# A change to a kernel

A Trainium2 kernel in raw Bass. Each change is traced through the code before it is run; then its result is given, and at the end why.

## The inputs

From the reference program:

~~~python
D_MODEL = 1024
BATCH = 1
SEQ = 512
DEPTH = 2
GRID_W = 64
CTX_LEN = 256
D_MIX = D_MODEL
GROUP_W = D_MIX // 4
HEAD_DIM = 64
NA_HEADS = GROUP_W // HEAD_DIM
NA_WIN_ROWS = 8
NA_WIN_COLS = 16
CONV_CH = GROUP_W
CONV_K = 31
GQA_Q_HEADS = GROUP_W // HEAD_DIM
GQA_KV_HEADS = GQA_Q_HEADS // 2
DIFF_HEADS = 4
DIFF_QK_DIM = GROUP_W // (2 * DIFF_HEADS)
DIFF_V_DIM = 2 * DIFF_QK_DIM
N_EXPERTS = 16
D_EXPERT = D_MODEL
EC_CAPACITY_FACTOR = 2
Q_BLOCK = 128
ROPE_BASE = 10000.0
EPS = 1e-6
IN_SPLITS = (
    NA_HEADS * HEAD_DIM, NA_HEADS * HEAD_DIM, NA_HEADS * HEAD_DIM,
    2 * CONV_CH,
    GQA_Q_HEADS * HEAD_DIM, GQA_KV_HEADS * HEAD_DIM, GQA_KV_HEADS * HEAD_DIM,
    2 * DIFF_HEADS * DIFF_QK_DIM, 2 * DIFF_HEADS * DIFF_QK_DIM, DIFF_HEADS * DIFF_V_DIM,
)
D_IN = sum(IN_SPLITS)
IN_OFFSETS = tuple(int(v) for v in np.cumsum(IN_SPLITS)[:-1])
kernel_name = "hybrid_parallel_group_diffusion_block"
~~~

The reference program's inputs, by name, type and shape:

~~~text
x: float32 [1, 512, 1024]
c: float32 [1, 1024]
ctx: float32 [1, 256, 1024]
c_ctx: float32 [1024]
norm1_g: float32 [2, 1024]
w_mod: float32 [2, 1024, 6144]
b_mod: float32 [2, 6144]
w_in: float32 [2, 1024, 2560]
na_rpb: float32 [2, 4, 15, 31]
conv_dw_w: float32 [2, 31, 256]
conv_dw_b: float32 [2, 256]
conv_ln_g: float32 [2, 256]
conv_ln_b: float32 [2, 256]
conv_pw_w: float32 [2, 256, 256]
conv_pw_b: float32 [2, 256]
gqa_qn_g: float32 [2, 64]
gqa_kn_g: float32 [2, 64]
diff_lq1: float32 [2, 32]
diff_lk1: float32 [2, 32]
diff_lq2: float32 [2, 32]
diff_lk2: float32 [2, 32]
diff_norm_g: float32 [2, 64]
w_out: float32 [2, 1024, 1024]
norm2_g: float32 [2, 1024]
w_router: float32 [2, 1024, 16]
w_gate: float32 [2, 16, 1024, 1024]
w_up: float32 [2, 16, 1024, 1024]
w_down: float32 [2, 16, 1024, 1024]
final_g: float32 [1024]
~~~

## The kernel

This version passes the check below. Parts that the changes do not touch are left out, as marked.

~~~python
from contextlib import ExitStack
import math
import numpy as np
import concourse.bass as bass
from concourse import mybir
F32 = mybir.dt.float32
I32 = mybir.dt.int32
U32 = mybir.dt.uint32
ALU = mybir.AluOpType
ACT = mybir.ActivationFunctionType
AX = mybir.AxisListType
P = 128
D = 1024
KD = D // P
LAT, CTX = 512, 256
TOK = LAT + CTX
TL, TC = LAT // P, CTX // P
LAYERS = 2
# ... lines 19 to 24 left out
E = 16
# ... lines 26 to 28 left out
BLK = 512
MOD_BLOCKS = 6 * D // BLK
IN_BLOCKS = 5
OUT_BLOCKS = D // BLK
PAIRS = E // 2
# ... lines 34 to 67 left out
N_EX, N_PT = 8, 2
PT_AT = WORK_AT
EX_AT = PT_AT + N_PT * 2 * TOK
# ... lines 71 to 73 left out
XT_AT = 4 * D
# ... lines 75 to 92 left out
def program(nc, a, out):
    ctx = ExitStack()
    with ctx:
        def sb(name, shape):
            return ctx.enter_context(nc.sbuf_tensor(name, shape, F32))
# ... lines 98 to 106 left out
        mod = sb("mod", [P, LAYERS, 48, 2])
# ... lines 108 to 113 left out
        rows_l = ctx.enter_context(nc.sbuf_tensor("rows_l", [P, PAIRS], I32))
        rows_c = ctx.enter_context(nc.sbuf_tensor("rows_c", [64, PAIRS], I32))
        add_l = ctx.enter_context(nc.sbuf_tensor("add_l", [64, E], I32))
# ... lines 117 to 122 stand in the diff
        def view(at, *shape, parts=P):
            n = int(np.prod(shape))
            v = arena[0:parts, at:at + n]
            if len(shape) == 2:
                v = v.rearrange("p (a b) -> p a b", b=shape[1])
            if len(shape) == 3:
                v = v.rearrange("p (a b c) -> p a b c", b=shape[1], c=shape[2])
            return v
        def sm(l, name):
            lo, hi = SMALL[name]
            return small[:, l, lo:hi]
        def cst(name, parts=P):
# ... lines 135 to 140 stand in the diff
        val = view(V_AT, 6, 640)
        acc, th, z = view(ACC_AT, 2, ACCW), view(TH_AT, 2, TOK), view(Z_AT, 2, ZW)
        a_raw = arena[:, ACC_AT:ACC_AT + 2 * TOK].rearrange("p (a b) -> p a b", b=TOK)
        tab = view(TAB_AT, 4, LAT)
        tmp = [view(TA_AT, TOK), view(TB_AT, TOK), view(TH_AT, TOK)]
        conv_y = view(Z_AT, 2, TOK)
        hn_tmp = [tmp[0], tmp[1], view(ACC_AT, TOK)]
        rope_tmp = [view(ACC_AT + TOK + i * LAT, LAT) for i in range(2)]
        ex = view(EX_AT, N_EX, TOK)
# ... lines 150 to 158 left out
        slot_l, gate_l, gate_c = view(SLOT_AT, PAIRS), view(SLOT_AT + 8, E), view(SLOT_AT + 24, PAIRS)
        slot_c = view(SLOT_AT + 32, PAIRS)
        iota_of = (view(XT_AT, LAT), iota)
        s_of = (view(XT_AT + LAT, LAT), s_lat)
        s_ctx, yc = view(XC_AT, CTX), view(EX_AT + 3 * TOK, D)
        y_two = u[:, :, :].rearrange("p k t -> p (k t)")[:, 4 * D:6 * D].rearrange("p (e d) -> p e d", d=D)
# ... lines 165 to 170 stand in the diff
        lg = view(LG_AT, 6, E)
        rank_t = view(SLOT_AT + 64, 64, parts=E).bitcast(U32)
        HE_L = (HE_AT, NINTH_AT + KD * BLK)
        he_of = [[view(HE_L[l] + i * KD * 64, KD, 64) for i in range(3 - l)] for l in range(LAYERS)]
        h_tok_of = [[view(at_ + i * 512, 512) for i in range(3 - l)] for l, at_ in enumerate((HTOK_AT, YL_AT))]
        xe_of = [[view(XE_AT + i * KD * 192, KD, 192) for i in range(2)], [view(HE_L[1] + 2 * KD * 64, KD, P)] * 2]
        assert HE_L[1] + 2 * KD * 64 + KD * P <= YL_AT
# ... lines 178 to 189 stand in the diff
                SINCE[n] = n_
                sig[n, 0] = sig[n, 1] = ctx.enter_context(nc.semaphore(n))
        def since(n, l):
            return l * SINCE[n]
        per_layer = "tap e_clear u_st e_s e_g e_xmm e_xev e_gu e_tanh e_h e_dn e_y e_sc e_acc self".split()
# ... lines 195 to 201 left out
        def parts_of(l, second=False):
            both = [(0, LAT, 0), (LAT, CTX, 1)]
            return both[:1] if (l and second) else both
        IN_ORDER = (1, 2, 0, 3, 4)
        MOD_C = MOD_BLOCKS
        STREAM = [("mod", m) for m in range(4)] + [("in", 0, 0)] + [("mod", m) for m in (4, 5)]
        STREAM += [("in", 0, 1)] + [("mod", m) for m in (6, 7)] + [("in", 0, b) for b in (2, 3, 4)]
# ... lines 209 to 215 stand in the diff
            for key in STREAMS[l]:
                at[key] = n_at
                n_at += 1
            at["exp", l] = n_at
            n_at += 12 * PAIRS
        LAST_7 = at["exp", 0] + max(j for j, s in enumerate(EXP_SLOTS[0]) if s == 7)
# ... lines 222 to 247 left out
        P_STEPS = [("blk", 0), v[0], v[1], ("mod", 4), v[2], ("pick", 4), v[3], ("mod", 5), v[4], ("pick", 5), v[5],
# ... lines 249 to 291 left out
        for l in range(LAYERS):
            at_l = Attention()
            at_l.base = dict(totals)
            tiles = [("lat", t) for t in range(TL)] + [("ctx", t) for t in range(TC if l == 0 else 0)]
# ... lines 296 to 327 left out
        def bias_table(l):
            return slots[slot_of[at["bias", l]]].rearrange("p k n -> p (k n)")[:, 0:4 * BIAS_DR * GRID_W]
# ... lines 330 to 332 left out
            q, j, _ = f
            return pair_at(q) + 4.0 / 9.0 * j
# ... lines 335 to 340 stand in the diff
            sp.dma_start(cond[:], a["cond"]).then_inc(sig["loaded"], 16)
            sp.dma_start(const[:], a["const"]).then_inc(sig["loaded"], 16)
# ... lines 343 to 356 left out
            for l in range(LAYERS):
# ... lines 358 to 368 left out
                for j in range(12 * PAIRS):
# ... lines 370 to 376 left out
                    elif j < 10 and s == 6:
                        sp.wait_ge(sig["u_st", l], 16 * (TL + (TC if l == 0 else 0)))
                    elif j < 10 and s in (7, 9):
                        sp.wait_ge(sig["ut_ev", l], since("ut_ev", l) + 2 * (TL + (TC if l == 0 else 0)))
                    fill(at["exp", l] + j, a["w_exp"][l, j // 12, j % 12])
            for k in range(KD):
                sp.wait_ge(sig["fin_out"], k + 1)
# ... lines 384 to 386 left out
        def _(pe):
# ... lines 388 to 396 left out
            def pay():
                while owed:
# ... lines 399 to 405 stand in the diff
                elif m >= 4:
                    pe.wait_ge(sig["mod_ev"], m - 1)
                for k in range(KD):
                    for c in range(2):
                        g = 2 * c + k % 2
                        mm = pe.matmul(ps[32 * g:32 * g + 32, bank, 0:256], cond_w[:, k, :],
                                       w[:, k, 256 * c:256 * c + 256], start=k < 2, stop=k >= KD - 2,
                                       tile_position=(0, 32 * g))
                mm.then_inc(sig["mod_mm"], 1)
                pay()
                owed.append((at["mod", m], sig["mod_mm"], m + 1))
            def mod_pick(m, bank, tok, c0=256):
                pe.wait_ge(sig["mod_cp"], m + 1)
                for x in range(2):
                    mm = pe.matmul(ps[:, bank, c0 + 4 * x:c0 + 4 + 4 * x], tok[:, P * x:P * x + P], cst("pick"),
                                   start=True, stop=True)
                mm.then_inc(sig["mod_pk"], 1)
            def modulation(ms):
                for m in ms:
                    mod_products(m, mod_bank(m))
                    if m > ms[0]:
# ... lines 427 to 451 stand in the diff
                for step in P_STEPS:
                    what = step[0]
                    if what == "blk":
# ... lines 455 to 458 left out
                        if blk == 0:
                            pe.wait_ge(sig["n1_root", l], since("n1_root", l) + 1)
                    elif what == "t":
                        kind, _, ct, _ = T_TILES[step[1]]
                        if nt >= 2:
                            pe.wait_ge(sig["t_ev", l], since("t_ev", l) + nt - 1)
# ... lines 465 to 555 left out
                if l == 0:
                    pe.wait_ge(sig["mod_ev"], MOD_LATE[0])
                at_l, s, s0 = A[l], at_sem, A[l].base
                steps = [(p - 0.57, "scores", p) for p in range(len(at_l.pairs))]
# ... lines 560 to 566 stand in the diff
                        qt, kt, rows, _ = sources(kind, g)
                        if i:
                            pe.wait_ge(s["s_max"], s0["units"] + 2 * i)
# ... lines 570 to 586 left out
                    elif what == "turn":
                        q, j, _ = at_l.fills[i]
                        h0, (where, _), _ = at_l.quads[q]
                        if i >= 4:
# ... lines 591 to 596 stand in the diff
                        for x, y in enumerate(blocks_):
                            p, e = at_l.heads[h0 + y // n]
                            mm = pe.transpose(ps[:, 3 + i % 4, P * x:P * x + P],
                                              ex[:, (2 * p + e) % N_EX, P * (y % n):P * (y % n) + P], cst("ident"))
                        mm.then_inc(s["t_mm"], 1)
                    elif what == "values":
# ... lines 603 to 609 left out
                        for x, kt in enumerate(ktiles):
                            for e in range(2):
                                p, y = at_l.heads[h0 + e]
                                v0 = sources(*at_l.pairs[p][:2])[3][y]
                                c0 = P * (len(ktiles) * e + x)
                                mm = pe.matmul(ps[64 * e:64 * e + 64, 7, 0:P], val[:, kt, v0:v0 + HD], pt[:, i % N_PT, c0:c0 + P],
# ... lines 616 to 624 stand in the diff
                if l == 0:
                    pe.wait_ge(sig["mod_ev"], MOD_N[0])
                for i in range(2):
                    pe.wait_ge(sig["dn_sq", l], since("dn_sq", l) + i + 1)
                    for t0, n, c in wp:
                        mm = pe.matmul(ps[:, 2 * i + c, 0:n], cst("ones_h"), ex[:, i, t0:t0 + n], start=True, stop=True)
# ... lines 631 to 638 left out
                for i in range(KD):
# ... lines 640 to 650 left out
                    pay()
                    if ct == 3:
# ... lines 653 to 665 stand in the diff
                        mod_products(m, 4 + m % 2)
                    pay()
                    for m in MOD_N:
                        mod_pick(m, 4 + m % 2, MOD_TOK["out"][m % 2])
                nt = TL + (TC if l == 0 else 0)
# ... lines 671 to 683 left out
                mm.then_inc(sig["r_mm", l], 1)
                pe.wait_ge(sig["o_ev", l], since("o_ev", l) + 8)
                if l == 0:
                    pe.wait_ge(sig["mod_ev"], MOD_R[0])
                for x in range(2 * nt):
                    if x == UT_FIRST:
                        pe.wait_ge(sig["r_aff", l], since("r_aff", l) + 1)
                        for t in range(nt):
                            mm = pe.transpose(ps[0:E, t // 4, P * (t % 4):P * (t % 4) + P], lg[:, t, :], cst("ident"))
                        mm.then_inc(sig["r_tr", l], 1)
# ... lines 694 to 771 left out
                pe.wait_ge(sig["mod_ev"], 2 * MOD_BLOCKS)
                for pp in range(PAIRS // 2):
                    for half_p in range(2):
                        buf, pair = half_p, 2 * pp + half_p
                        pe.wait_ge(sig["e_xev", l], pp * 8 + (half_p + 1) * 4)
# ... lines 777 to 784 left out
                        def transpose_h(i):
                            pe.wait_ge(sig["e_h", l], pp * (2 * NI) + NI * half_p + i + 1)
# ... lines 787 to 789 left out
                        def scatter(part):
                            if part == 0:
                                pe.wait_ge(sig["e_s", l], pp * 2 + half_p + 1)
                                pe.wait_ge(sig["e_xev", l], min(pair + 2, PAIRS) * 4)
                            pe.wait_ge(sig["e_y", l], DN * pair + DN // 2 * (part + 1))
                            for dt in range(4 * part, 4 * part + 4):
# ... lines 796 to 804 stand in the diff
                            for e in range(2):
                                n = n0 + 2 * x + e
                                w.append(ready(n))
                                if both and x == 0:
                                    pe.wait_ge(sig["e_y", l], pp * (2 * DN) + (DN * half_p + 4 + e))
# ... lines 810 to 815 left out
                            if both:
                                if x == 0:
                                    pe.wait_ge(sig["e_y", l], pp * (2 * DN) + (DN * half_p + 6))
# ... lines 819 to 822 left out
                        for dh in range(2):
                            w = []
                            for i in range(NI):
# ... lines 826 to 839 left out
                                if dn == 1:
                                    for ii in range(1, NI):
                                        transpose_h(ii)
                                    if not both:
                                        pe.wait_ge(sig["e_acc", l], (pp * 2 + half_p) * 8)
# ... lines 845 to 858 left out
                if both:
                    pe.wait_ge(sig["e_s", l], 1)
                    pe.wait_ge(sig["e_y", l], DN * PAIRS + DN // 2)
                    for dt in range(KD):
                        if dt == KD // 2:
                            pe.wait_ge(sig["e_y", l], DN * (PAIRS + 1))
                        pe.wait_ge(sig["e_acc", l], FILLS - 1 + dt)
# ... lines 866 to 875 stand in the diff
            act.activation(cond_t[:], cond[:], ACT.Tanh, scale=0.5).then_inc(sig["cond_tanh"], 1)
            def mod_copy(m, bank, tok):
                act.wait_ge(sig["mod_mm"], m + 1)
# ... lines 879 to 884 stand in the diff
                        if k >= 3:
                            act.wait_ge(sig["n2_add", l], since("n2_add", l) + k - 2)
                        act.activation(ex[:, k % 2 if k else 3, 0:t1], h[:, k, 0:t1], ACT.Square).then_inc(sig["n2_sq", l], 1)
                        continue
                    if k >= 2:
                        act.wait_ge(sig["n1_mm", l], since("n1_mm", l) + k - 1)
                    if l:
                        act.wait_ge(sig["e_acc", l - 1], FILLS + k + 1)
                    act.activation(ex[:, k % 2, 0:t1], h[:, k, 0:t1], ACT.Square).then_inc(sig["n1_sq", l], 1)
                if which == "n2":
# ... lines 895 to 901 stand in the diff
                if which == "n2" and l == 0:
                    for m in MOD_N:
                        mod_copy(m, 4 + m % 2, MOD_TOK["out"][m % 2])
                sh = 0 if which == "n1" else 24
                for t0, n, c in parts:
                    for k in range(KD):
# ... lines 908 to 913 stand in the diff
                    act.wait_ge(sig["lam_dot"], 2 * LAYERS)
                    act.activation(lam[:, 0:4], lam[:, 0:4], ACT.Exp).then_inc(sig["lam_exp"], 1)
                norm("n1", l, parts_of(l))
                act.wait_ge(sig["n1_u", l], since("n1_u", l) + 2 * KD)
                nt = nv = 0
                pc = parts_of(0)[:2 - l]
                wc = pc[-1][0] + pc[-1][1]
                for step in P_STEPS:
                    what = step[0]
                    if what == "t":
# ... lines 924 to 926 left out
                        act.wait_ge(sig["t_mm", l], since("t_mm", l) + nt + 1)
# ... lines 928 to 949 left out
                    elif what == "c_var":
                        act.wait_ge(sig["c_var", l], since("c_var", l) + 1)
                        act.activation(tmp[2][:, 0:wc], bank2(6, wc), ACT.Sqrt,
                                       bias=cst("eps")).then_inc(sig["c_root", l], 1)
# ... lines 954 to 960 left out
                    elif what == "c_pw":
                        co = step[1]
                        act.wait_ge(sig["c_pw", l], since("c_pw", l) + co + 1)
                        act.activation(conv_y[:, co, 0:wc], bank2(6, wc), ACT.Identity, scale=0.5,
                                       bias=sm(l, "pw_b")[:, co:co + 1]).then_inc(sig["c_out", l], 1)
                    elif what == "hn_sq":
                        i = step[1]
                        wd = t_width(l, HN[i][1])
                        act.activation(hn_tmp[i][:, 0:wd], qk[:, HN[i][0], 0:wd], ACT.Square).then_inc(sig["hn_sq", l], 1)
                    elif what == "hn":
# ... lines 971 to 973 left out
                        act.activation(hn_tmp[i][:, 0:wd], bank2(HN_BANK[i], wd), ACT.Sqrt,
                                       bias=cst("eps")).then_inc(sig["hn_root", l], 1)
# ... lines 976 to 980 left out
                last.then_inc(sig["c_y", l], 1)
                at_l, s, s0 = A[l], at_sem, A[l].base
# ... lines 983 to 990 stand in the diff
                                       bias=negmax[:, i % 16:i % 16 + 1],
                                       accum_out=sums[:, i % 16:i % 16 + 1]).then_inc(s["s_exp"], 1)
                    elif what == "turned":
# ... lines 994 to 1007 left out
                for i in range(2):
                    act.activation(ex[:, i, 0:wc], u[:, 6 + i, 0:wc], ACT.Square).then_inc(sig["dn_sq", l], 1)
                for i in range(2):
                    act.wait_ge(sig["dn_mm", l], since("dn_mm", l) + i + 1)
                    act.activation(ex[:, i, 0:wc], bank2(2 * i, wc), ACT.Sqrt, bias=cst("eps")).then_inc(sig["dn_root", l], 1)
                act.wait_ge(sig["dn_done", l], since("dn_done", l) + 2)
                norm("n2", l, parts_of(l, True))
                nt = TL + (TC if l == 0 else 0)
                act.wait_ge(sig["r_cp", l], since("r_cp", l) + 1)
                act.activation(lg[:, 0:nt, :], lg[:, 0:nt, :], ACT.Exp).then_inc(sig["r_exp", l], 1)
                for x in range(2 * nt):
                    if x == UT_FIRST:
                        act.wait_ge(sig["r_tr", l], since("r_tr", l) + 1)
# ... lines 1021 to 1050 left out
                for pp in range(PAIRS // 2):
                    for half_p in range(2):
# ... lines 1053 to 1065 left out
                        def take_y(dh, i):
                            act.wait_ge(sig["e_dn", l], pp * (2 * DN) + DN * half_p + (DN // 2) * dh + i + 1)
                            final = both and 2 * pp + half_p + 1 == PAIRS
# ... lines 1069 to 1104 left out
                        more = 2 * pp + half_p + 1 < PAIRS
                        if more:
                            take_gather(1 - half_p, pp * 2 + half_p + 1, range(2))
                        for i in range(1, NI):
                            take_y(0, i)
                        if more:
# ... lines 1111 to 1123 stand in the diff
            def link(ins, key):
                selfs[key] = selfs.get(key, 0) + 1
                ins.then_inc(sig[key], 1)
                dve.wait_ge(sig[key], selfs[key])
            dve.wait_ge(sig["loaded"], 48)
            for l in range(LAYERS):
                lv = sm(l, "lam").rearrange("p (a b) -> p a b", b=DQ)
                for i in range(2):
                    dve.tensor_tensor_reduce(ex[:, i, 0:DQ], lv[:, 2 * i, :], lv[:, 2 * i + 1, :], 1.0, 0.0, ALU.mult,
                                             ALU.add, lam[:, 2 * l + i:2 * l + i + 1]).then_inc(sig["lam_dot"], 1)
# ... lines 1134 to 1137 left out
            dve.tensor_copy(cond_w[:, :, :].rearrange("p k (r c) -> p k r c", c=2),
                            cond[:].unsqueeze(2).to_broadcast([P, KD, 16, 2])).then_inc(sig["cond_done"], 1)
# ... lines 1140 to 1145 left out
            def mod_copy(m, bank, tok):
                dve.wait_ge(sig["mod_mm"], m + 1)
                dve.tensor_copy(tok, ps[:, bank, 0:256]).then_inc(sig["mod_cp"], 1)
            def mod_add(m, bank, l, j, c0=256):
                dve.wait_ge(sig["mod_pk"], m + 1)
                dve.tensor_tensor(mod[:, l, bass.ds(j * 4, 4), :].rearrange("p (c x) d -> p x c d", x=2),
                                  ps[:, bank, c0:c0 + 8].rearrange("p (x c d) -> p x c d", x=2, c=2),
                                  bm[:, l, bass.ds(j * 4, 4), :].rearrange("p (c x) d -> p x c d", x=2),
                                  ALU.add).then_inc(sig["mod_ev"], 1)
# ... lines 1155 to 1159 left out
            def make_gain(l, i):
                g = sm(l, ("norm1", "norm2")[i]).rearrange("p (k c) -> p k c", c=2)
                dve.scalar_tensor_tensor(gain[:, i, :, :], mod[:, l, 24 * i + 8:24 * i + 16, :], 1.0, g, ALU.add,
                                         ALU.mult).then_inc(sig["gain_done"], 1)
                dve.wait_ge(sig["gain_done"], 2 * l + i + 1)
            def invert(l, part):
                t0, n, c = part
# ... lines 1167 to 1179 stand in the diff
                    dve.wait_ge(sig["n1_root", 0], 1)
                    for part in parts_of(0):
                        invert(0, part)
                    modulation(range(4))
                    dve.wait_ge(sig["mod_ev"], 4)
# ... lines 1185 to 1190 left out
                if l == 0:
                    steps = [x for x in P_STEPS if x[0] in ("mod", "pick")]
# ... lines 1193 to 1198 left out
                dve.wait_ge(sig["z_zero", l], since("z_zero", l) + 1)
                if l == 0:
                    dve.wait_ge(sig["y_zero"], 16)
# ... lines 1202 to 1246 left out
                def head_norm(i):
# ... lines 1248 to 1252 left out
                    dve.scalar_tensor_tensor(qk[:, tile, 0:wd], qk[:, tile, 0:wd], gcol, hn_tmp[i][:, 0:wd], ALU.mult,
                                             ALU.mult).then_inc(sig["hn_done", l], 1)
                def rotate(i):
# ... lines 1256 to 1258 left out
                    dve.tensor_tensor(t, ps[:, 2 * (i % 2), :], tab[:, tb + 1, :], ALU.mult).then_inc(sig["rp_done", l], 1)
                    link(dve.tensor_tensor(qk[:, tile, 0:LAT], qk[:, tile, 0:LAT], tab[:, tb, :], ALU.mult), me)
                    dve.wait_ge(sig["rp_done", l], since("rp_done", l) + i + 1)
                    dve.tensor_tensor(qk[:, tile, 0:LAT], qk[:, tile, 0:LAT], t, ALU.add).then_inc(sig["rp_add", l], 1)
# ... lines 1263 to 1281 left out
                steps = [(u // 2 + 1.05 + 0.01 * (u % 2), "top", u) for u in range(2 * len(at_l.pairs))]
                for p, (kind, _, _, _) in enumerate(at_l.pairs):
# ... lines 1284 to 1290 stand in the diff
                        kind, g, where, t = at_l.pairs[p]
                        dst, low = ex[:, i % N_EX, :], negmax[:, i % 16:i % 16 + 1]
# ... lines 1293 to 1301 left out
                        if kind == "N" and where == "lat":
                            if p < 8:
                                dve.wait_ge(sig["bias_done", l], since("bias_done", l) + 1)
# ... lines 1305 to 1307 left out
                            dve.tensor_tensor_reduce(dst[:, 0:kn], src, bt[:, 2 * g + x, off:off + kn], -1.0, low,
                                                     ALU.add, ALU.min, low).then_inc(s["s_max"], 1)
# ... lines 1310 to 1313 left out
                        if i == 2 * last_biased + 1:
                            dve.wait_ge(s["s_max"], s0["units"] + i + 1)
                            dve.sem_inc(used[slot_of[at["bias", l]]], 1)
                    elif what == "inverse":
                        p, x = i
                        kind = at_l.pairs[p][0]
                        if kind == "D":
# ... lines 1321 to 1327 left out
                            dve.scalar_tensor_tensor(e0, e1, rsum[:, c + 1:c + 2], e0, ALU.mult, ALU.add).then_inc(s["s_rec"], 1)
                        else:
                            c = (2 * p + x) % 16
                            dve.wait_ge(s["s_exp"], s0["units"] + 2 * p + x + 1)
                            dve.reciprocal(rsum[:, c:c + 1], sums[:, c:c + 1]).then_inc(s["s_rec"], 1)
                    elif what == "turned":
                        q, j, _ = at_l.fills[i]
                        dve.wait_ge(s["t_mm"], s0["fills"] + i + 1)
                        if q >= N_PT:
                            dve.wait_ge(s["o_mm"], s0["quads"] + q - N_PT + 1)
# ... lines 1338 to 1346 stand in the diff
                    link(dve.reciprocal(ex[:, i, 0:wc], ex[:, i, 0:wc]), me)
                    dve.scalar_tensor_tensor(u[:, 6 + i, 0:wc], u[:, 6 + i, 0:wc], qn_s[:, 1:2], ex[:, i, 0:wc], ALU.mult,
                                             ALU.mult).then_inc(sig["dn_done", l], 1)
                for i in range(KD):
# ... lines 1351 to 1355 left out
                    if 0 < i < KD - 1:
# ... lines 1357 to 1360 left out
                        dve.tensor_tensor(ex[:, 3, 0:wd], ex[:, 3, 0:wd], ex[:, i % 2, 0:wd], ALU.add).then_inc(sig["n2_add", l], 1)
                dve.wait_ge(sig["o_ev", l], since("o_ev", l) + 8)
                if l == 0:
                    dve.wait_ge(sig["mod_ev"], MOD_N[0])
# ... lines 1365 to 1369 left out
                nt = TL + (TC if l == 0 else 0)
                dve.wait_ge(sig["r_grp", l], since("r_grp", l) + 1)
                dve.tensor_copy(rt[0:16 * nt, :], ps[0:16 * nt, 2, 0:256]).then_inc(sig["r_cpy", l], 1)
                dve.wait_ge(sig["r_mm", l], since("r_mm", l) + 1)
# ... lines 1374 to 1406 left out
                for e in range(2):
                    part = slice(64 * e, 64 * e + 64)
                    last = dve.tensor_copy(rows_l[part, :], ps[part, 3, e:E:2])
                if both:
                    for e in range(2):
                        part = slice(32 * e, 32 * e + 32)
# ... lines 1413 to 1415 left out
                if both:
# ... lines 1417 to 1420 left out
                    for e in range(4):
                        part = slice(32 * e, 32 * e + 32)
                        dve.tensor_copy(gate_c[part, :], ps[part, 3, 3 * tk + 32 + e % 2:3 * tk + 48:2])
                for e in range(2):
                    part = slice(64 * e, 64 * e + 64)
                    dve.tensor_copy(slot_l[part, :], ps[part, 3, e:E:2])
                if both:
                    dve.memset(slot_c[64:P, :], -1.0)
                    for e in range(2):
                        part = slice(32 * e, 32 * e + 32)
# ... lines 1431 to 1435 left out
                if l == 0:
# ... lines 1437 to 1439 left out
                    dve.wait_ge(sig["mod_ev"], 2 * MOD_BLOCKS)
                NI = 3 if both else 2
                h_tok = h_tok_of[l]
                for pp in range(PAIRS // 2):
                    for half_p in range(2):
                        if not both:
                            dve.wait_ge(sig["e_sc", l], (pp * 2 + half_p) * 8)
                            dve.tensor_scalar(s_lat, iota, slot_l[:, bass.ds(pp * 2 + half_p, 1)], None,
                                              ALU.is_equal).then_inc(sig["e_s", l], 1)
                        for i in range(NI):
                            dve.wait_ge(sig["e_tanh", l], pp * (2 * NI) + NI * half_p + i + 1)
                            dve.scalar_tensor_tensor(h_tok[i], h_tok[i], 1.0, ps[:, 2 * i, :], ALU.add,
                                                     ALU.mult).then_inc(sig["tap", l], 1)
                            dve.wait_ge(sig["tap", l], pp * (2 * NI) + (2 * TAPS + NI * half_p + i + 1))
                            if i < 2:
                                dve.wait_ge(sig["e_gu", l], pp * 16 + 8 * half_p + 7 + i)
                            else:
                                dve.wait_ge(sig["e_cgu"], pp * 8 + 4 * half_p + 4)
                            gate = gate_l[:, bass.ds(pp * 4 + 2 * half_p + i, 1)] if i < 2 else gate_c[:, bass.ds(pp * 2 + half_p, 1)]
                            dve.scalar_tensor_tensor(h_tok[i], h_tok[i], gate, ps[:, 2 * i + 1, :], ALU.mult,
                                                     ALU.mult).then_inc(sig["e_h", l], 1)
                        if both and 2 * pp + half_p + 1 == PAIRS:
                            dve.wait_ge(sig["iota_ld"], 16)
                            dve.tensor_scalar(s_of[0], iota_of[0], slot_l[:, PAIRS - 1:PAIRS], None, ALU.is_equal)
                            dve.memset(yc[64:P, :], 0.0)
                            dve.tensor_scalar(s_ctx, iota_of[0][:, 0:CTX], slot_c[:, PAIRS - 1:PAIRS], None,
                                              ALU.is_equal).then_inc(sig["e_s", l], 1)
                        for dt in range(0 if both else KD):
# ... lines 1468 to 1473 stand in the diff
                                                    ALU.mult, ALU.add)
                for n in range(FILLS if both else 0):
# ... lines 1476 to 1481 left out
                    last.then_inc(sig["e_acc", l], 1)
                if both:
                    dve.wait_ge(sig["e_acc", l], FILLS)
                for dt in range(KD if both else 0):
                    dve.wait_ge(sig["e_sc", l], FILLS + dt + 1)
                    add_to(dt, 0, ps[:, 6 + dt % 2, :])
# ... lines 1488 to 1497 stand in the diff
            for l in range(LAYERS):
                pool.wait_ge(sig["n1_pre", l], since("n1_pre", l) + 2 * KD)
                pool.memset(z[:, :, :], 0.0).then_inc(sig["z_zero", l], 1)
                if l == 0:
                    pool.wait_ge(sig["z_zero", l], 1)
                    zeros = arena[:, Z_AT:Z_AT + D].unsqueeze(1).to_broadcast([P, TL + TC, D])
                    pool.dma_start(y_rows.rearrange("(p t) d -> p t d", p=P), zeros).then_inc(sig["y_zero"], 16)
# ... lines 1505 to 1512 left out
                last.then_inc(sig["bias_done", l], 1)
                at_l, s, s0 = A[l], at_sem, A[l].base
                for hd, (p, x) in enumerate(at_l.heads):
# ... lines 1516 to 1519 left out
                    pool.tensor_scalar(e0, e0, rsum[:, c0:c0 + 1], None, ALU.mult).then_inc(s["p_norm"], 1)
                nt = TL + (TC if l == 0 else 0)
                pool.wait_ge(sig["n2_pre", l], since("n2_pre", l) + KD * len(parts_of(l, True)))
# ... lines 1523 to 1670 left out
~~~

## The check

Each version is built for the chip and then run in the instruction-level simulator with its race detector on. The run must end, and the outputs must be finite and agree with the reference within bounds. A version can fail by a data race, a semaphore race, a deadlock, NaN or inf, wrong values, a read of memory that it has not written, or a refusal by the build. The simulator fills memory that was never written with NaN and refuses most reads of bytes that still belong to an earlier tile.

## Change 1, to the kernel above

~~~diff
--- before.py
+++ after.py
@@ -117,6 +117,7 @@
         add_c = ctx.enter_context(nc.sbuf_tensor("add_c", [32, E], I32))
         ranks = ctx.enter_context(nc.sbuf_tensor("ranks", [TK, 64], U32))
         mx6 = sb("mx6", [P, 8])
+        inv_t = mx6
         ps = ctx.enter_context(nc.psum_tensor("ps", [P, 8, 512], F32))
         y_rows = nc.dram_tensor("y_rows", [TOK, D], F32, kind="Internal").ap()
         u_rows = nc.dram_tensor("u_rows", [TOK, D], F32, kind="Internal").ap()
@@ -135,6 +136,8 @@
             lo, hi = CONST[name]
             return const[0:parts, lo:hi]
         psf = ps[:, :, :].rearrange("p b n -> p (b n)")
+        def spread_to(c):
+            return ps[:, 0, CTX:CTX + CTX] if c else ps[:, 1, 0:LAT]
         def bank2(b, n=TOK):
             return psf[:, 512 * b:512 * b + n]
         qk = view(QK_AT, 11, TOK)
@@ -165,6 +168,7 @@
         yrl, yrc = y_two[0:64, :, :], y_two[64:96, :, :]
         y_back = u[:, :, :].rearrange("p k t -> p (k t)").rearrange("p (t d) -> p t d", d=D)
         rt = view(RT_AT, 256)
+        squares = [view(XT_AT + i * LAT, LAT) for i in range(3)]
         MOD_TOK = {"start": [view(EX_AT + 3 * TOK + i * 256, 256) for i in range(4)], "in": [view(TA_AT, 256), view(TB_AT, 256)],
                    "context": [view(MODC_AT + i * 256, 256) for i in range(2)],
                    "out": [view(MODT_AT + i * 256, 256) for i in range(2)]}
@@ -178,12 +182,12 @@
         filled = [ctx.enter_context(nc.semaphore(f"filled{s}")) for s in range(10)]
         used = [ctx.enter_context(nc.semaphore(f"used{s}")) for s in range(10)]
         names = ("loaded x_loaded stored cond_tanh cond_done mod_mm mod_cp mod_pk mod_ev self0 gain_done lam_dot lam_exp fin_mm fin_sq "
-                 "fin_root fin_rinv fin_out y_zero iota_ld y_back e_addl e_addc").split()
+                 "fin_add fin_root fin_rinv fin_rb fin_out y_zero iota_ld y_back e_addl e_addc").split()
         sig = {n: ctx.enter_context(nc.semaphore(n)) for n in names}
         SINCE = {}
         for names_, n_ in (("n1_sq n1_mm n2_sq o_mm o_ev", 8), ("n2_add", 6), ("n2_mm", 1), ("n1_pre n1_u n2_pre n2_u", 16), ("t_mm t_ev", 15),
                            ("v_mm v_ev", 18), ("z_done c_sq c_lin c_tanh c_pw c_out dn_sq dn_mm dn_root dn_done", 2),
-                           ("n1_root n2_root z_zero c_mean c_cent c_var c_root c_act bias_done r_mm r_cp r_exp r_aff r_tr "
+                           ("n1_root n1_inv n1_rb n2_root n2_inv n2_rb z_zero c_mean c_cent c_var c_root c_act bias_done r_mm r_cp r_exp r_aff r_tr "
                             "r_afft r_rank r_ptr r_rows r_slot c_y r_grp r_cpy", 1), ("tables layer_in", 16), ("hn_sq hn_mm hn_root hn_done", 3),
                            ("rp_mm rp_done rp_add", 7),   ("ut_mm ut_ev", 12)):
             for n in names_.split():
@@ -209,7 +213,7 @@
         STREAM += [("bias", 0)] + [("mod", m) for m in range(8, 13)]
         STREAM += [("out", 0, 0), ("out", 0, 1)] + [("mod", m) for m in range(13, 2 * MOD_BLOCKS)]
         STREAMS = [STREAM, [("in", 1, b) for b in range(IN_BLOCKS)] + [("bias", 1)] + [("out", 1, b) for b in range(OUT_BLOCKS)]]
-        EXP_SLOTS = ((2, 3, 6, 7, 1, 4, 5, 0) * 10 + (2, 3, 6, 1, 4, 5, 0) * 2 + (2, 3), (0, 4, 5, 2, 3, 1, 8, 6, 7, 9))
+        EXP_SLOTS = ((2, 3, 6, 7, 1, 4, 5, 0) * 10 + (2, 3, 6, 1, 4, 5, 0) * 2 + (2, 3), (0, 4, 5, 2, 3, 1, 8, 6, 7, 9) + (0, 4, 5, 2, 3, 1, 8, 6, 7) * 10)
         SLOTS = [[0, 1, 2, 3] * 3 + [0, 1, 2, 3, 0, 2, 3, 0, 2, 3, 1, 4, 5, 0, 2, 3, 1, 4, 5, 0], [0, 2, 3, 1, 0, 2, 3, 1]]
         at, n_at = {}, 0
         for l in range(LAYERS):
@@ -335,6 +339,9 @@
         def mod_bank(m):
             return 2 + m if m < 4 else 6 + m % 2
         MOD_LATE = range(8, 13)
+        MOD_FILL = range(8, 12)
+        def late_bank(i):
+            return 5 + i % 2 if MOD_LATE[i] in MOD_FILL else 2
         block = ctx.enter_context(nc.Block())
         @block.sync
         def _(sp):
@@ -399,7 +406,7 @@
                     release(owed.pop(0))
             def mod_products(m, bank):
                 w = ready(at["mod", m])
-                if m in MOD_LATE:
+                if m == MOD_LATE[-1]:
                     pe.wait_ge(sig["mod_ev"], m)
                 elif m >= MOD_R[2]:
                     pe.wait_ge(sig["mod_cp"], m - 1)
@@ -427,25 +434,41 @@
                         mod_pick(m - 1, mod_bank(m - 1), MOD_TOK["start"][(m - 1) % 4])
                 pay()
                 mod_pick(ms[-1], mod_bank(ms[-1]), MOD_TOK["start"][ms[-1] % 4])
-            def norm_sum(which, l, parts, ks=range(KD)):
+            def token_sums(squares, tiles, start, stop):
+                for t in range(tiles):
+                    mm = pe.matmul(ps[:, 0, 4 * t:4 * t + 4], squares[:, P * t:P * t + P], cst("ones_d")[:, 0:4],
+                                   start=start and t == 0, stop=stop and t == tiles - 1)
+                return mm
+            def norm_sum(l, ks=range(KD)):
                 for k in ks:
-                    pe.wait_ge(sig[which + "_sq", l], since(which + "_sq", l) + k + 1)
-                    for t0, n, c in parts:
+                    pe.wait_ge(sig["n1_sq", l], since("n1_sq", l) + k + 1)
+                    if l:
+                        mm = token_sums(ex[:, k % 2, :], TL + TC, k == 0, k == KD - 1)
+                    for t0, n, c in parts_of(0)[:0 if l else 2]:
                         mm = pe.matmul(ps[:, c, 0:n], cst("ones_d"), ex[:, k % 2, t0:t0 + n],
                                        start=k == 0, stop=k == KD - 1)
-                    mm.then_inc(sig[which + "_mm", l], 1)
+                    mm.then_inc(sig["n1_mm", l], 1)
             def final_sum(k):
-                pe.wait_ge(sig["fin_sq"], k + 1)
-                pe.matmul(ps[:, 0, :], cst("ones_d"), ex[:, k % 2, 0:LAT], start=k == 0,
-                          stop=k == KD - 1).then_inc(sig["fin_mm"], 1)
+                if k == KD // 2 - 1:
+                    pe.wait_ge(sig["fin_add"], k)
+                else:
+                    pe.wait_ge(sig["fin_sq"], k + 1)
+                token_sums(squares[0 if k == KD // 2 - 1 else 2 - k % 2], TL, k == KD // 2 - 1, k == KD - 1).then_inc(sig["fin_mm"], 1)
+            def spread(tiles):
+                for t in range(tiles):
+                    mm = pe.transpose(spread_to(t // TL)[:, P * (t % TL):P * (t % TL) + P],
+                                      inv_t[:, t:t + 1].to_broadcast([P, P]), cst("ident"))
+                return mm
             pe.wait_ge(sig["loaded"], 48)
             for l in range(LAYERS):
                 if l == 0:
-                    norm_sum("n1", l, parts_of(l))
+                    norm_sum(l)
                     pe.wait_ge(sig["cond_done"], 1)
                     modulation(range(4))
                 else:
                     pe.wait_ge(sig["e_acc", 0], FILLS + KD)
+                    pe.wait_ge(sig["n1_inv", l], since("n1_inv", l) + 1)
+                    spread(TL + TC).then_inc(sig["n1_rb", l], 1)
                 nt = nv = 0
                 pc = parts_of(0)[:2 - l]
                 now = None
@@ -560,7 +583,8 @@
                 steps += [(fill_at(f) + 2.54, "turn", i) for i, f in enumerate(at_l.fills)]
                 steps += [(pair_at(q) + 4.8, "values", q) for q in range(len(at_l.quads))]
                 if l == 0:
-                    steps += [(32.3 + 2.5 * x, "mod", x) for x in range(5)] + [(33.3 + 2.5 * x, "pick", x) for x in range(5)]
+                    steps += [(x - 0.45 - 0.07 * (x == 3), "mod", x) for x in range(4)] + [(34.8, "mod", 4)]
+                    steps += [(x + 0.45 + 0.15 * (x == 3), "pick", x) for x in range(4)] + [(35.8, "pick", 4)]
                 for _, what, i in sorted(steps):
                     if what == "scores":
                         kind, g, where, t = at_l.pairs[i]
@@ -591,6 +615,8 @@
                             owner = at_l.fills[i - 4][2]
                             done = evacuated(at_l, i - 4)
                             pe.wait_ge(s["t_act" if owner == "ACT" else "t_dve"], done[0 if owner == "ACT" else 1])
+                        if l == 0 and i in (2, 3):
+                            pe.wait_ge(sig["mod_ev"], MOD_FILL[i] + 1)
                         n = len(quad_tiles(at_l, q))
                         blocks_ = range(4 * j, min(4 * j + 4, 2 * n))
                         pe.wait_ge(s["p_norm"], s0["heads"] + h0 + blocks_[-1] // n + 1)
@@ -616,9 +642,10 @@
                                                start=x == 0, stop=x == len(ktiles) - 1, tile_position=(0, 64 * e))
                         mm.then_inc(s["o_mm"], 1)
                     elif what == "mod":
-                        mod_products(MOD_LATE[i], 2)
+                        mod_products(MOD_LATE[i], late_bank(i))
                     elif what == "pick":
-                        mod_pick(MOD_LATE[i], 2, MOD_TOK["context"][i % 2])
+                        pay()
+                        mod_pick(MOD_LATE[i], late_bank(i), MOD_TOK["context"][i % 2])
                 pay()
                 pe.wait_ge(s["o_ev"], s0["quads"] + len(at_l.quads))
                 wp = parts_of(0)[:2 - l]
@@ -653,13 +680,20 @@
                         owed.append((at["out", l, blk], sig["o_mm", l], since("o_mm", l) + i + 1))
                 pay()
                 pe.wait_ge(sig["n2_add", l], since("n2_add", l) + KD - 2)
-                for t0, n, c in wp:
+                for t0, n, c in wp[:0 if l else 2]:
                     pe.matmul(ps[:, c, 0:n], cst("ones_d"), ex[:, 3, t0:t0 + n], start=True, stop=False)
+                if l:
+                    token_sums(ex[:, 3, :], TL, True, False)
                 pe.wait_ge(sig["n2_sq", l], since("n2_sq", l) + KD)
-                for t0, n, c in wp:
+                for t0, n, c in wp[:0 if l else 2]:
                     mm = pe.matmul(ps[:, c, 0:n], cst("ones_d"), ex[:, (KD - 1) % 2, t0:t0 + n], start=False, stop=True)
+                if l:
+                    mm = token_sums(ex[:, (KD - 1) % 2, :], TL, False, True)
                 mm.then_inc(sig["n2_mm", l], 1)
                 pay()
+                if l:
+                    pe.wait_ge(sig["n2_inv", l], since("n2_inv", l) + 1)
+                    spread(TL).then_inc(sig["n2_rb", l], 1)
                 if l == 0:
                     pe.wait_ge(sig["o_ev", l], KD)
                     for m in MOD_N:
@@ -796,9 +830,8 @@
                                 pe.wait_ge(sig["e_acc", l], pp * 16 + half_p * 8 + max(dt - 1, 0))
                                 pe.matmul(ps[:, 6 + dt % 2, :], yl[:, P * dt:P * dt + P], s_lat, start=True,
                                           stop=True).then_inc(sig["e_sc", l], 1)
-                                if pair + 1 == PAIRS and part:
-                                    for x in ((), (0, 1), (2, 3), (4,))[dt - 4]:
-                                        final_sum(x)
+                                if pair + 1 == PAIRS and dt >= 5:
+                                    final_sum(dt - 2)
                         for x in range(4):
                             half, gu = x // 2, x % 2
                             w = []
@@ -866,10 +899,12 @@
                         pe.matmul(ps[:, 2 + 2 * (dt % 2), 0:CTX], yc[:, P * dt:P * dt + P], s_ctx, start=True, stop=True)
                         pe.matmul(ps[:, 6 + dt % 2, :], yl[:, P * dt:P * dt + P], s_of[0], start=True,
                                   stop=True).then_inc(sig["e_sc", l], 1)
-                        norm_sum("n1", 1, parts_of(1), {4: (0, 1), 5: (2, 3), 6: (4,), 7: (5,)}.get(dt, ()))
-                    norm_sum("n1", 1, parts_of(1), (6, 7))
-            for k in (KD - 3, KD - 2, KD - 1):
+                        norm_sum(1, {4: (0, 1), 5: (2, 3), 6: (4,), 7: (5,)}.get(dt, ()))
+                    norm_sum(1, (6, 7))
+            for k in (KD - 2, KD - 1):
                 final_sum(k)
+            pe.wait_ge(sig["fin_rinv"], 1)
+            spread(TL).then_inc(sig["fin_rb"], 1)
         @block.scalar
         def _(act):
             act.wait_ge(sig["loaded"], 48)
@@ -879,6 +914,9 @@
                 act.activation(tok, ps[:, bank, 0:256], ACT.Copy).then_inc(sig["mod_cp"], 1)
             def norm(which, l, parts):
                 t1 = parts[-1][0] + parts[-1][1]
+                nt = t1 // P
+                if which == "n1" and l:
+                    act.activation(inv_t[:, 7:8], cst("eps"), ACT.Sqrt)
                 for k in range(KD):
                     if which == "n2":
                         act.wait_ge(sig["o_ev", l], since("o_ev", l) + k + 1)
@@ -895,7 +933,10 @@
                     act.wait_ge(sig["n2_mm", l], since("n2_mm", l) + 1)
                 else:
                     act.wait_ge(sig["n1_mm", l], since("n1_mm", l) + KD)
-                act.activation(ex[:, 2, 0:t1], bank2(0, t1), ACT.Sqrt, bias=cst("eps")).then_inc(sig[which + "_root", l], 1)
+                to, sums_ = ex[:, 2, 0:t1], bank2(0, t1)
+                if l:
+                    to, sums_ = inv_t[:, 0:nt], ps[:, 0, 0:4 * nt].rearrange("p (t x) -> p t x", x=4)[:, :, 0]
+                act.activation(to, sums_, ACT.Sqrt, bias=cst("eps")).then_inc(sig[which + "_root", l], 1)
                 if which == "n1" and l == 0:
                     for m in range(4):
                         mod_copy(m, mod_bank(m), MOD_TOK["start"][m])
@@ -908,6 +949,13 @@
                         act.wait_ge(sig[which + "_pre", l], since(which + "_pre", l) + KD * c + k + 1)
                         act.activation(u[:, k, t0:t0 + n], u[:, k, t0:t0 + n], ACT.Identity,
                                        bias=mod[:, l, sh + k, c:c + 1]).then_inc(sig[which + "_u", l], 1)
+            def final_square(k):
+                act.wait_ge(sig["e_acc", LAYERS - 1], 8 * (PAIRS - 1) + k + 1)
+                if 3 <= k < 6:
+                    act.wait_ge(sig["fin_add"], k - 2)
+                elif k >= 6:
+                    act.wait_ge(sig["fin_mm"], k - 4)
+                act.activation(squares[2 - k % 2 if k else 0], h[:, k, 0:LAT], ACT.Square).then_inc(sig["fin_sq"], 1)
             for l in range(LAYERS):
                 if l == 0:
                     act.wait_ge(sig["x_loaded"], 16)
@@ -983,8 +1031,14 @@
                 steps = [(u // 2 + 1.86 + 0.01 * (u % 2), "exp", u) for u in range(2 * len(at_l.pairs))]
                 steps += [(fill_at(f) + 5.01, "turned", i) for i, f in enumerate(at_l.fills) if f[2] == "ACT"]
                 steps += [(pair_at(q) + 7.61, "out", q) for q in range(len(at_l.quads))]
+                if l == 0:
+                    steps += [(x + 1.865, "mod", x) for x in range(4)]
                 for _, what, i in sorted(steps):
-                    if what == "exp":
+                    if what == "mod":
+                        if i >= 2:
+                            act.wait_ge(sig["mod_pk"], MOD_LATE[i] - 1)
+                        mod_copy(MOD_LATE[i], late_bank(i), MOD_TOK["context"][i % 2])
+                    elif what == "exp":
                         kn = keys(at_l.pairs[i // 2])
                         act.wait_ge(s["s_max"], s0["units"] + i + 1)
                         act.activation(ex[:, i % N_EX, 0:kn], ex[:, i % N_EX, 0:kn], ACT.Exp, scale=-1.0,
@@ -1111,13 +1165,15 @@
                             take_gather(1 - half_p, pp * 2 + half_p + 1, range(2, 4))
                         for i in range(NI):
                             take_y(1, i)
-            for k in range(KD):
-                act.wait_ge(sig["e_acc", LAYERS - 1], 8 * (PAIRS - 1) + k + 1)
-                if k >= 2:
-                    act.wait_ge(sig["fin_mm"], k - 1)
-                act.activation(ex[:, k % 2, 0:LAT], h[:, k, 0:LAT], ACT.Square).then_inc(sig["fin_sq"], 1)
-            act.wait_ge(sig["fin_mm"], KD)
-            act.activation(ex[:, 2, 0:LAT], ps[:, 0, :], ACT.Sqrt, bias=cst("eps")).then_inc(sig["fin_root"], 1)
+                            if not both and not more and i == 0:
+                                act.activation(inv_t[:, 7:8], cst("eps"), ACT.Sqrt)
+                                for k in range(KD // 2):
+                                    final_square(k)
+            for k in range(KD // 2, KD):
+                final_square(k)
+            act.wait_ge(sig["fin_mm"], KD // 2 + 1)
+            act.activation(inv_t[:, 0:TL], ps[:, 0, 0:4 * TL].rearrange("p (t x) -> p t x", x=4)[:, :, 0], ACT.Sqrt,
+                           bias=cst("eps")).then_inc(sig["fin_root"], 1)
         @block.vector
         def _(dve):
             selfs = {}
@@ -1167,13 +1223,18 @@
                 link(dve.reciprocal(ex[:, 2, t0:t0 + n], ex[:, 2, t0:t0 + n]), ("self", l))
             def norm(which, l, parts, inverted=False):
                 dve.wait_ge(sig[which + "_root", l], since(which + "_root", l) + 1)
+                if l:
+                    nt = (parts[-1][0] + parts[-1][1]) // P
+                    dve.reciprocal(inv_t[:, 0:nt], inv_t[:, 0:nt]).then_inc(sig[which + "_inv", l], 1)
+                    dve.wait_ge(sig[which + "_rb", l], since(which + "_rb", l) + 1)
                 i = 0 if which == "n1" else 1
                 for t0, n, c in parts:
-                    if not inverted:
+                    if not inverted and l == 0:
                         invert(l, (t0, n, c))
                     for k in range(KD):
                         dve.scalar_tensor_tensor(u[:, k, t0:t0 + n], h[:, k, t0:t0 + n], gain[:, i, k, c:c + 1],
-                                                 ex[:, 2, t0:t0 + n], ALU.mult, ALU.mult).then_inc(sig[which + "_pre", l], 1)
+                                                 spread_to(c) if l else ex[:, 2, t0:t0 + n], ALU.mult,
+                                                 ALU.mult).then_inc(sig[which + "_pre", l], 1)
             for l in range(LAYERS):
                 me = ("self", l)
                 if l == 0:
@@ -1284,7 +1345,7 @@
                     steps += [(p + 2.31, "inverse", (p, 0))] if kind == "D" else [(p + 1.43 + 0.01 * i, "inverse", (p, i)) for i in range(2)]
                 steps += [(fill_at(f) + 4.76, "turned", i) for i, f in enumerate(at_l.fills) if f[2] == "DVE"]
                 if l == 0:
-                    steps += [(33.6 + 2.5 * x, "mod", x) for x in range(5)] + [(34.6 + 2.5 * x, "pick", x) for x in range(5)]
+                    steps += [(x + 2.07, "pick", x) for x in range(4)] + [(36.1, "mod", 4), (37.1, "pick", 4)]
                 for _, what, i in sorted(steps, key=lambda x: x[0]):
                     if what == "top":
                         p, x = i // 2, i % 2
@@ -1338,9 +1399,9 @@
                         n = P * min(4, 2 * len(quad_tiles(at_l, q)) - 4 * j)
                         dve.tensor_copy(pt[:, q % N_PT, 512 * j:512 * j + n], ps[:, 3 + i % 4, 0:n]).then_inc(s["t_dve"], 1)
                     elif what == "mod":
-                        mod_copy(MOD_LATE[i], 2, MOD_TOK["context"][i % 2])
+                        mod_copy(MOD_LATE[i], late_bank(i), MOD_TOK["context"][i % 2])
                     elif what == "pick":
-                        mod_add(MOD_LATE[i], 2, MOD_LATE[i] // MOD_BLOCKS, MOD_LATE[i] % MOD_BLOCKS)
+                        mod_add(MOD_LATE[i], late_bank(i), MOD_LATE[i] // MOD_BLOCKS, MOD_LATE[i] % MOD_BLOCKS)
                 wc = TOK if l == 0 else LAT
                 for i in range(2):
                     dve.wait_ge(sig["dn_root", l], since("dn_root", l) + i + 1)
@@ -1468,6 +1529,11 @@
                             dve.wait_ge(sig["e_sc", l], pp * 16 + 8 * half_p + dt + 1)
                             dve.scalar_tensor_tensor(h[:, dt, 0:LAT], ps[:, 6 + dt % 2, :], mod[:, l, 40 + dt, 0:1],
                                                      h[:, dt, 0:LAT], ALU.mult, ALU.add).then_inc(sig["e_acc", l], 1)
+                            if 2 * pp + half_p + 1 == PAIRS and 0 < dt < KD // 2:
+                                dve.wait_ge(sig["fin_sq"], dt + 1)
+                                if dt > 1:
+                                    dve.wait_ge(sig["fin_add"], dt - 1)
+                                dve.tensor_tensor(squares[0], squares[0], squares[2 - dt % 2], ALU.add).then_inc(sig["fin_add"], 1)
                 def add_to(dt, c, src):
                     t0, n = ((0, LAT), (LAT, CTX))[c]
                     return dve.scalar_tensor_tensor(h[:, dt, t0:t0 + n], src, mod[:, l, 40 + dt, c:c + 1], h[:, dt, t0:t0 + n],
@@ -1488,10 +1554,10 @@
                     add_to(dt, 1, ps[:, 2 + 2 * (dt % 2), 0:CTX]).then_inc(sig["e_acc", l], 1)
                 dve.wait_ge(sig["e_acc", l], FILLS + KD if both else 8 * PAIRS)
             dve.wait_ge(sig["fin_root"], 1)
-            dve.reciprocal(ex[:, 2, 0:LAT], ex[:, 2, 0:LAT]).then_inc(sig["fin_rinv"], 1)
-            dve.wait_ge(sig["fin_rinv"], 1)
+            dve.reciprocal(inv_t[:, 0:TL], inv_t[:, 0:TL]).then_inc(sig["fin_rinv"], 1)
+            dve.wait_ge(sig["fin_rb"], 1)
             for k in range(KD):
-                dve.scalar_tensor_tensor(u[:, k, 0:LAT], h[:, k, 0:LAT], sm(0, "final")[:, k:k + 1], ex[:, 2, 0:LAT], ALU.mult,
+                dve.scalar_tensor_tensor(u[:, k, 0:LAT], h[:, k, 0:LAT], sm(0, "final")[:, k:k + 1], spread_to(0), ALU.mult,
                                          ALU.mult).then_inc(sig["fin_out"], 1)
         @block.gpsimd
         def _(pool):
~~~

### Trace

1. Hunks in order.
- `inv_t = mx6` ([P,8]) and `spread_to(c)` (bank 1 for latent, bank 0 cols 256:512 for context) are new.
- `squares` is new: three 512-wide views at XT_AT.
- New semaphores: `fin_add`, `fin_rb`, and `n1_inv n1_rb n2_inv n2_rb`, the last four with SINCE 1.
- `EXP_SLOTS[1]` grows from 10 to 100 entries.
- `MOD_FILL` and `late_bank` put modulation blocks 8..11 in banks 5/6 and block 12 in bank 2.
- PE: the `mod_products` wait, `token_sums`, `norm_sum(l)`, `final_sum`, `spread`, new times for mod/pick, a `mod_ev` wait before turns 2 and 3, and layer 1 norm sums.
- ACT: Sqrt on [P,6] or [P,4], dummy Sqrt into column 7, `final_square`, late copies.
- DVE: small reciprocal, wait on `*_rb`, PSUM operand in the norm, final adds, final scale.

2. Late modulation, layer 0. Banks are 5, 6, 5, 6, 2. Could m=10 overwrite bank 5 while m=8 is unread? m=10 takes the printed branch `elif m >= 4: pe.wait_ge(sig["mod_ev"], m - 1)` unless MOD_R[2] is reached first (its value is omitted). That is mod_ev >= 9, so m=8 has been added. For m=11 the value is 10. m=12 waits for 12.
Turns use `3 + i % 4`: turns 0 and 1 use banks 3, 4; turn 2 bank 5; turn 3 bank 6. Turn 2 waits mod_ev >= 11 and turn 3 waits 12, which are the adds of m=10 and m=11. The banks are guarded.

3. Can those waits form a cycle? Four late PE entries run at x-0.45 (2.48 for x=3). mod 2 at 1.55 needs the DVE pick 0 at 2.07, which stands behind the tops of pair 1 (2.05, 2.06). Pair 1's scores are issued at 0.43, before 1.55. mod 3 at 2.48 needs DVE pick 1 at 3.07, behind the tops of pair 2, whose scores go at 1.43. PE pick 0 at 0.45 needs the ACT copy at 1.865, behind exp unit 0, whose scores went at -0.57. No cycle shows. The exact order of turn 3 and pick 3 depends on `pair_at`, whose lines are left out.
Token buffers: ACT copy 2 waits mod_pk >= 9, so pick of m=8 has read buffer 0. That holds.

4. Layer 0 norms. `if l:` is false in ACT and in DVE, so `to` stays `ex[:, 2, ...]`, `invert` runs, and PE uses `parts_of(0)[:2]`. No `n1_inv`, `n1_rb`, `n2_inv` or `n2_rb` is touched in layer 0. `pe.wait_ge(sig["n1_inv", l]...)` stands in the else branch of `if l == 0`.

5. Arithmetic of layer 1. `token_sums` puts stationary squares (128 tokens) against four columns of ones_d, so partition = token and the sum goes to cols 4t..4t+3. Only t=0 of k=0 sets start, which clears bank 0's bits; the other tiles then overwrite first and add afterwards, on disjoint columns. ACT reads every fourth column, six values. The transpose of a broadcast column gives inv[token j] at column j on all partitions. Operands are SBUF stationary and PSUM output, and the DVE op has a single PSUM tensor input. Values are right if the chain runs.

6. Semaphore counts of that chain. The declaration puts `n1_inv n1_rb n2_inv n2_rb` in the tuple with 1, and
`sig[n, 0] = sig[n, 1] = ctx.enter_context(nc.semaphore(n))`
makes one semaphore serve both layers. `since` returns `l * SINCE[n]`, so since("n1_inv", 1) = 1.
PE, l=1: `pe.wait_ge(sig["n1_inv", l], since("n1_inv", l) + 1)` waits for 2.
Who increments n1_inv? Only `dve.reciprocal(inv_t...).then_inc(sig[which + "_inv", l], 1)`, under `if l:`. With LAYERS = 2, `norm("n1", 1, ...)` gives one increment. Could an omitted line add one in layer 0? Omitted lines are unchanged from the version before, in which no semaphore of this name existed, so none can. The maximum is 1.

7. Does DVE perhaps pass and do more? After the reciprocal it waits `sig["n1_rb"] >= since + 1` = 2. n1_rb is incremented only by PE's `spread(TL + TC).then_inc(sig["n1_rb", l], 1)`, placed behind PE's own wait for 2. PE stops at n1_inv = 1, DVE at n1_rb = 0. ACT then waits on n1_pre. Even a passed n1_inv would leave n1_rb at 1 against 2. The n2 pair has the same offset: one increment each, waited at 2.

8. Are other new counts sound? fin_mm: final_sum runs for k = 3, 4, 5, 6, 7, five increments, and ACT waits KD//2 + 1 = 5. fin_add: three increments (dt 1..3), PE waits 3. `final_square` reuses squares[1] at k=3 after fin_add 1, squares[2] at k=4 after fin_add 2, squares[1] at k=5 after fin_add 3, then squares[2] at k=6 after fin_mm 2 and squares[1] at k=7 after fin_mm 3. These agree. `fin_*` names carry no layer offset, so fin_rinv and fin_rb at 1 are right.

9. Does a race come before the stall? In layer 1, DVE would read banks 0 and 1 while PE goes on to the projections, whose banks are omitted, but both engines are already stopped before that. The dummy Sqrt writes column 7 of mx6 on ACT after layer 0's experts; the layer 0 router use lies before the DVE work those experts needed. The XT_AT reuse occurs only at the end of layer 1, never reached. EXP_SLOTS[1] covers 96 fills; its indexing line is omitted, and nothing printed contradicts it.

10. Weighing. The stall at layer 1's first norm is certain on every schedule: one increment per semaphore against waits for two. Possible races in layer 0's late modulation closed on the mod_ev waits as far as printed. The forecast is a deadlock, with PE stuck on n1_inv and DVE on n1_rb.

Verdict before the run: it deadlocks (chance of passing: 3 in 100).

### Result

The version deadlocked.

~~~text
DeadlockException: Deadlock detected!
simulate(): machine quiescent with 42 timeline(s) still parked — deadlock:
  core 0 I-13285: parked on SemWait { wait: SyncWait { sync_type: semaphore, id: 152, ant_name: Some("n1_pre"), wait_mode: sem_ge_imm, wait_value: Some(17), wait_reg: None }, receive_overhead_ns: 8 }
  core 0 I-15332: parked on SemWait { wait: SyncWait { sync_type: semaphore, id: 172, ant_name: Some("n1_rb"), wait_mode: sem_ge_imm, wait_value: Some(2), wait_reg: None }, receive_overhead_ns: 7 }
[cut]
~~~

## Trying a fix

Step 6 found it, with step 7. DVE is parked on n1_rb for 2, and ACT on n1_pre for 17. The message is cut, so PE's n1_inv wait is unseen. The four inv/rb names never rise in layer 0 and need an offset of 0.

~~~diff
--- before.py
+++ after.py
@@ -188,5 +188,6 @@
         for names_, n_ in (("n1_sq n1_mm n2_sq o_mm o_ev", 8), ("n2_add", 6), ("n2_mm", 1), ("n1_pre n1_u n2_pre n2_u", 16), ("t_mm t_ev", 15),
                            ("v_mm v_ev", 18), ("z_done c_sq c_lin c_tanh c_pw c_out dn_sq dn_mm dn_root dn_done", 2),
-                           ("n1_root n1_inv n1_rb n2_root n2_inv n2_rb z_zero c_mean c_cent c_var c_root c_act bias_done r_mm r_cp r_exp r_aff r_tr "
+                           ("n1_inv n1_rb n2_inv n2_rb", 0),
+                           ("n1_root n2_root z_zero c_mean c_cent c_var c_root c_act bias_done r_mm r_cp r_exp r_aff r_tr "
                             "r_afft r_rank r_ptr r_rows r_slot c_y r_grp r_cpy", 1), ("tables layer_in", 16), ("hn_sq hn_mm hn_root hn_done", 3),
                            ("rp_mm rp_done rp_add", 7),   ("ut_mm ut_ev", 12)):
~~~

With offset 0 the PE and DVE waits ask for 1, which the single layer 1 increment of each semaphore supplies; both norms are mended together. The final norm's counts agree. The risk is what the stall hid: banks 0 and 1 are now read by DVE in layer 1, and the squares views reuse XT_AT, while several neighbouring lines are left out. The shared semaphores still carry no layer 0 increments, so passing is more likely than not. Chance of passing: 77 in 100.

The patched version passed the check.

The pass confirms that the offset of 0 clears the stall and that the layer 1 norms behind it run clean in the simulator; the patched version was not run on a chip. The patch cures the fault and gives up no part of the change. Writing 1 at the two PE waits and the DVE wait is another place to mend. One run tested all four names together, so neither pair is proven alone.

## Why change 1 failed

The rule is that of `since`: `l * SINCE[n]` is right only where layer 0 really makes `SINCE[n]` increments on the semaphore that both layers share. Before the change the norm's signals, such as `n1_root`, rose in both layers, so their declared counts held.

A chip would hang too (not run), since the Trainium skill's page on debugging hangs names unsatisfiable semaphore waits as a cause of hangs.

The trace in hindsight. The forecast was right. Step 6 decided it, and step 7 found the same for the semaphore that DVE waits on and placed ACT's wait.

Step 3 left the order of turn 3 and pick 3 open because `pair_at` is left out. Step 9 rested on left-out lines for the router's use of `mx6` and for the `EXP_SLOTS` indexing, and left the layer 1 uses of banks 0 and 1 unexamined behind the stall. The patched version passes with these parts unchanged, so the simulator finds no fault there.

To carry over. When a new semaphore joins a table of per-layer counts in a kernel whose layers share one semaphore, check that every earlier layer really makes the increments that the offset assumes, above all when the increment stands under a layer condition.
